# A change to a kernel

A Trainium2 kernel in raw Bass. Each change is traced through the code before it is run; then its result is given, and at the end why.

## The inputs

From the reference program:

~~~python
D_MODEL = 2048
BATCH = 1
SEQ = 256
DEPTH = 1
CHUNK = 64
RET_WIDTH = D_MODEL // 2
ATT_WIDTH = D_MODEL - RET_WIDTH
RET_HEADS = 8
ATT_HEADS = 8
RET_HEAD_DIM = RET_WIDTH // RET_HEADS
ATT_HEAD_DIM = ATT_WIDTH // ATT_HEADS
MIX_WIDTH = RET_WIDTH + ATT_WIDTH
IN_WIDTH = 4 * RET_WIDTH + 3 * ATT_WIDTH
LEFT_CHUNKS = 8
BAND = (LEFT_CHUNKS + 1) * CHUNK
REL_CLIP = 128
REL_SIZE = (CHUNK - 1) + REL_CLIP + 1
D_FF = 4 * D_MODEL
ROPE_BASE = 10000.0
EPS = 1e-6
GN_EPS = 1e-5
kernel_name = "hymba_retention_chunkattn_sqrelu_block"
_drawn_inputs = setup_inputs
def setup_inputs(seed: int = 0) -> dict:
    key = jax.random.key(seed)
    ks = jax.random.split(key, 12)
    f32 = jnp.float32
    nrm = lambda k, shape, scale: jax.random.normal(k, shape, f32) * scale
    return {
        "x": jax.random.normal(ks[0], (BATCH, SEQ, D_MODEL), f32),
        "norm1_g": 1.0 + nrm(ks[1], (DEPTH, D_MODEL), 0.05),
        "w_in": nrm(ks[2], (DEPTH, D_MODEL, IN_WIDTH), D_MODEL ** -0.5),
        "ret_norm_g": 1.0 + nrm(ks[3], (DEPTH, RET_WIDTH), 0.05),
        "q_norm_g": 1.0 + nrm(ks[4], (DEPTH, ATT_HEAD_DIM), 0.05),
        "k_norm_g": 1.0 + nrm(ks[5], (DEPTH, ATT_HEAD_DIM), 0.05),
        "rel_bias": nrm(ks[6], (DEPTH, ATT_HEADS, REL_SIZE), 0.2),
        "w_out": nrm(ks[7], (DEPTH, MIX_WIDTH, D_MODEL), MIX_WIDTH ** -0.5),
        "norm2_g": 1.0 + nrm(ks[8], (DEPTH, D_MODEL), 0.05),
        "w_ff1": nrm(ks[9], (DEPTH, D_MODEL, D_FF), D_MODEL ** -0.5),
        "w_ff2": nrm(ks[10], (DEPTH, D_FF, D_MODEL), D_FF ** -0.5),
    }
def setup_inputs(seed=0):
    import zlib
    import numpy as np
    out = dict(_drawn_inputs(seed))
    spreads = {}
    factors = {'ret_norm_g': 2.876, 'q_norm_g': 8.0, 'k_norm_g': 8.0, 'rel_bias': 3.01}
    for name, (base, spread) in spreads.items():
        noise = np.random.default_rng([zlib.crc32(name.encode()), seed]).standard_normal(out[name].shape)
        drawn = base * np.exp(spread * noise) if base else spread * noise
        out[name] = __import__('jax').numpy.asarray(drawn.astype(out[name].dtype))
    for name, factor in factors.items():
        out[name] = (out[name] * factor).astype(out[name].dtype)
    return out
~~~

## The kernel

This version passes the check below. Parts that the changes do not touch are left out, as marked.

~~~python
from contextlib import ExitStack
import numpy as np
import concourse.bass as bass
from concourse import mybir
P = 128
D_MODEL, SEQ, CHUNK = 2048, 256, 64
HEADS, HD = 8, 128
D_FF = 4 * D_MODEL
REL_CLIP = 128
EPS, GN_EPS = 1e-6, 1e-5
ROPE_BASE = 10000.0
MT = SEQ // P
KT = D_MODEL // P
N_ATT, N_RET, N = 3 * HD, 4 * HD, 512
SLAB_KT = 4
SLABS = KT // SLAB_KT
PIECES = 8
PIECE_KT = KT // PIECES
SLOTS = 4
AHEAD = 2
OUT_GROUPS = D_MODEL // N
WARM_UP = 13
FF_ROUNDS = D_FF // D_MODEL
G_OUT = 2 * HEADS
SCORE_COLS = SEQ + P
G_LAST = G_OUT + OUT_GROUPS - 2
RING = 3
RAW = 5
FORMS = 11
A11, A12, A22, S1, S2N, S3N, S4, REST = 0, 1, 2, 3, 4, 5, 6, 7
PAIRS = 4 * FF_ROUNDS
SLAB_ORDER = []
# ... lines 33 to 37 left out
SLAB_NO = {owner_step: s for s, owner_step in enumerate(SLAB_ORDER)}
MIX_ORDER = list(range(HEADS, 2 * HEADS)) + list(range(HEADS))
GV_NORM1, GV_NORM2, GV_RET, GV_Q, GV_K = 0, KT, 2 * KT, 2 * KT + HEADS, 2 * KT + HEADS + 1
GV = GV_K + 1
def hybrid_block(nc, x, x_cols, w_att, w_ret, w_out, w_up, w_down, gains, rel_windows, rope_cos, rope_sin, decay, out):
    f32, f32r = mybir.dt.float32, mybir.dt.float32r
    ALU, ACT, AX = mybir.AluOpType, mybir.ActivationFunctionType, mybir.AxisListType
    with ExitStack() as ctx:
        def sb(name, shape, dt=f32):
            return ctx.enter_context(nc.sbuf_tensor(name, shape, dt))
        def sem(name):
            return ctx.enter_context(nc.semaphore(name))
        base = (nc.sbuf_base + 31) // 32 * 32
        arena = sb("arena", [P, 204 * 256])
        def at(name, kb, shape, dt=f32):
            return nc.alloc_sbuf_tensor_at(name, shape, dt, offset=base + int(kb * 1024))
        xs = at("xs", 0, [P, MT, D_MODEL])
        hF_hi = at("hF_hi", 16, [P, FORMS, N], f32r)
        hF_lo = at("hF_lo", 38, [P, FORMS, N], f32r)
        dF_hi = at("dF_hi", 60, [P, FORMS, N], f32r)
        dF_lo = at("dF_lo", 82, [P, FORMS, N], f32r)
        w_hi = at("w_hi", 104, [P, RING * SLAB_KT * N], f32r)
        w_lo = at("w_lo", 128, [P, RING * SLAB_KT * N], f32r)
        raw = at("raw", 152, [P, RAW, SLAB_KT * N])
        hid = at("hid", 192, [P, MT, N])
        q1 = at("q1", 196, [P, N])
# ... lines 64 to 119 left out
        r_zn = at("r_zn", 99.5, [P, MT, HD])
        xc = [at("xc0", 200, [P, SLAB_KT * SEQ])[:]]
        xc += [dec[:].rearrange("p h n -> p (h n)")[:, b * SLAB_KT * SEQ:(b + 1) * SLAB_KT * SEQ] for b in range(3)]
        acc = [[ctx.enter_context(nc.psum_tensor(f"acc{p}{m}", [P, N], f32)) for m in range(MT)] for p in range(2)]
        bankA, bankB, bankC, bankD = [ctx.enter_context(nc.psum_tensor(f"bank{b}", [P, N], f32)) for b in "ABCD"]
        bH, bY, bZ, bW = acc[1][0], acc[1][1], acc[0][0], acc[0][1]
        bX, bF, bT = bankC, bankD, [bankA, bankB]
        x_in = [sem(f"x_in{c}") for c in range(OUT_GROUPS)]
        xc_in = [sem(f"xc_in{q}") for q in range(PIECES)]
        half_in = [sem(f"half_in{s}") for s in range(SLABS)]
        gains_in = sem("gains_in")
        rope_in = sem("rope_in")
        decay_in = sem("decay_in")
        xc_hi = sem("xc_hi")
        xc_lo = sem("xc_lo")
        bias_in = sem("bias_in")
        slab_in = [sem(f"slab_in{s}") for s in range(SLABS)]
        hi_done = sem("hi_done")
        lo_done = sem("lo_done")
        piece_used = sem("piece_used")
        m0_done = sem("m0_done")
# ... lines 141 to 196 left out
        half_used = sem("half_used")
        slab_hi = sem("slab_hi")
        slab_lo = sem("slab_lo")
        raw_in = [sem(f"raw_in{r}") for r in range(RAW)]
        summed = sem("summed")
# ... lines 202 to 222 left out
        def piece_cols(n):
            return PIECE_KT * n
        def piece(buffer, q, first, last):
            start = q % SLOTS * PIECE_KT * N
            return buffer[:, start + first:start + last]
        def tile_cols(m):
            return slice(m * P, (m + 1) * P)
        def kind(p):
            return "R" if p < 0 else "UUDD"[p % 4]
        def weights(p):
            if p < 0:
                return w_out, OUT_GROUPS - 2
            g, c = p // 4, 2 * (p % 2)
            return (w_up, 4 * g + c) if kind(p) == "U" else (w_down, 4 * g + c)
        def sources(p):
            order = [(p - 1, "Z1")]
            if p > 0:
                order.append((p - 1, "e"))
            if p < PAIRS:
                order.append((p, "a"))
            order.append((p - 1, "Z2"))
            if p < PAIRS:
                order += [(p, "b"), (p, "d")]
            return order + [(p - 1, "H1"), (p - 1, "H2")]
        LAST_READ = {"a": "P4", "b": "P7", "d": "P3", "e": "Q2"}
        READ_AT = {"Q1": "a", "P5": "a", "P6": "a", "P4": "a", "P7": "b", "P3": "d", "Q2": "e"}
# ... lines 249 to 259 left out
        def slab_no(p, step):
            return SLAB_NO[p, step]
        PLAN = raw_plan()
        def place(p, name):
            if p < 0:
                return 1, ("Z1", "Z2", "H1", "H2").index(name)
            first, second = (3, 2) if kind(p) == "D" else (2, 3)
            return {"a": (0, 0), "b": (1, 0), "e": (0, 1), "d": (1, 1), "Z1": (1, first), "Z2": (1, second),
                    "H1": (0, first), "H2": (0, second)}[name]
        def raw_of(s):
            p, step = SLAB_ORDER[s]
            return PLAN[p, READ_AT.get(step, step)]
        def ring(s):
            return slice((s + 2) % RING * SLAB_KT * N, ((s + 2) % RING + 1) * SLAB_KT * N)
        def up_block(u, n):
            return 8 * (u // 4) + 4 * (u % 4) + n
        def added(p):
            return 2 * OUT_GROUPS + 4 * (2 * (p // 4) + p % 4 - 2)
        def bank_read(engine, p, n):
            if kind(p) == "U":
                engine.wait_ge(relu_ok, up_block(p, n) + 1)
            elif kind(p) == "D":
                engine.wait_ge(acc_read_dve, added(p) + n + 1)
            else:
                engine.wait_ge(acc_read_dve, 2 * (OUT_GROUPS - 2) + n + 1)
        X_FORMS = {"Q1": 1, "P5": 3, "P6": 6, "P7": 6, "P3": 7, "Z1": 9, "Z2": 11}
        D_FORMS = {"Q1": 3, "P5": 4, "P6": 5, "P7": 6, "P3": 7, "Z1": 9, "Z2": 11}
        block = ctx.enter_context(nc.Block())
        @block.sync
        def _(sp):
            def load_slab(g, s, src, n):
                if not isinstance(g, int) or g > 0:
                    sp.wait_ge(lo_done, 8 * g - 8 + 2 * s + 2)
                sp.dma_start(raw[:, s, 0:SLAB_KT * n], src).then_inc(slab_in[s], 16)
            def load_group(g, table, index, n):
                for s in range(SLABS):
                    load_slab(g, s, table[bass.ds(index * (SLABS * P) + s * P, P), :], n)
            half_x, half_w = PIECE_KT * SEQ, PIECE_KT * N_ATT
            x_pieces = x_cols.rearrange("p k t -> p (k t)")
            for q in range(PIECES):
                s, o = q // 2, q % 2
                sp.dma_start(xc[s][:, o * half_x:(o + 1) * half_x],
                             x_pieces[:, q * half_x:(q + 1) * half_x]).then_inc(xc_in[q], 16)
                sp.dma_start(raw[:, s, o * half_w:(o + 1) * half_w],
                             w_att[s * P:(s + 1) * P, o * half_w:(o + 1) * half_w]).then_inc(
                                 slab_in[s] if o else half_in[s], 16)
                if q == 0:
                    sp.dma_start(gv[:], gains).then_inc(gains_in, 16)
            x_rows = x.rearrange("b (m p) d -> p (b m) d", p=P)
            for c in range(OUT_GROUPS):
                sp.dma_start(xs[:, :, c * N:(c + 1) * N], x_rows[:, :, c * N:(c + 1) * N]).then_inc(x_in[c], 16)
                if c == 0:
                    load_slab(1, 0, w_ret[0:P, :], N_RET)
            load_slab(1, 1, w_ret[P:2 * P, :], N_RET)
            load_slab(1, 2, w_ret[2 * P:3 * P, :], N_RET)
            sp.dma_start(bias[:], rel_windows).then_inc(bias_in, 16)
            load_slab(1, 3, w_ret[3 * P:4 * P, :], N_RET)
            sp.dma_start(cosb[:], rope_cos.rearrange("(m p) d -> p m d", p=P)).then_inc(rope_in, 16)
            sp.dma_start(sinb[:], rope_sin.rearrange("(m p) d -> p m d", p=P)).then_inc(rope_in, 16)
            sp.wait_ge(xc_lo, KT // 2)
            sp.dma_start(dec[:], decay).then_inc(decay_in, 16)
            with sp.Fori(1, HEADS) as h:
                load_group(2 * h, w_att, h, N_ATT)
                load_group(2 * h + 1, w_ret, h, N_RET)
            for c in range(OUT_GROUPS - 1):
                load_group(G_OUT + c, w_out, c, N)
            for p in range(PAIRS + 1):
                for owner, name in sources(p):
                    table, first = weights(owner)
                    c, k = place(owner, name)
                    r, _, (after, pieces) = PLAN[owner, name]
                    if pieces:
                        sp.wait_ge(lo_done, 8 * G_LAST + pieces)
                    elif after >= 0:
                        sp.wait_ge(slab_lo, after + 1)
                    row = ((first + c) * SLABS + k) * P
                    sp.dma_start(raw[:, r, :], table[row:row + P, :]).then_inc(raw_in[r], 16)
            out_rows = out.rearrange("b (m p) d -> p (b m) d", p=P)
            for p in (PAIRS - 2, PAIRS - 1):
                for n in range(4):
                    c, m = 2 * (p % 2) + (n < 2), n % 2
                    sp.wait_ge(acc_read_dve, added(p) + n + 1)
                    sp.dma_start(out_rows[:, m, c * N:(c + 1) * N], xs[:, m, c * N:(c + 1) * N]).then_inc(stored, 16)
            sp.wait_ge(stored, 4 * MT * 16)
        @block.gpsimd
        def _(pool):
            nc.gpsimd.memset(neg_half[:], -0.5).then_inc(half_ok, 1)
            nc.gpsimd.memset(ident[:], 0.0).then_inc(zeroed, 1)
            pool.wait_ge(zeroed, 1)
            nc.gpsimd.affine_select(out=ident[:], in_=ident[:], compare_op=ALU.not_equal, fill=1.0, base=0,
                                    pattern=[[-1, P]], channel_multiplier=1).then_inc(ident_ok, 1)
            pool.wait_ge(half_ok, 1)
            pool.wait_ge(me_ok, 1)
            nc.gpsimd.tensor_tensor(rstd1[:], me[:], neg_half[:, 0:MT], ALU.pow).then_inc(rstd1_ok, 1)
            pool.wait_ge(bias_in, 16)
            nc.gpsimd.memset(bias[0:CHUNK, :, P + CHUNK:2 * P], -1e30).then_inc(mask_ok, 1)
            def att_power(h):
                pool.wait_ge(a_ms_ok, h + 1)
                nc.gpsimd.tensor_tensor(a_rs[:], a_ms[:], neg_half[:], ALU.pow).then_inc(a_rs_ok, 1)
            def ret_power(h):
                pool.wait_ge(r_ve_ok, h + 1)
                nc.gpsimd.tensor_tensor(r_rs[:], r_ve[:], neg_half[:, 0:MT], ALU.pow).then_inc(r_rs_ok, 1)
            with pool.Fori(0, HEADS) as h:
                att_power(h)
                ret_power(h)
            def add_slabs(p):
                table, first = weights(p)
                pool.wait_ge(summed, 2 * p + 1)
                row = ((first + 1) * SLABS + 1) * P
                nc.gpsimd.dma_start(raw[:, PLAN[p, "b"][0], :], table[row:row + P, :],
                                    accum_op=ALU.add).then_inc(b_summed, 16)
                pool.wait_ge(slab_lo, slab_no(p, "P6") + 1)
                row = (first * SLABS + 1) * P
                nc.gpsimd.dma_start(raw[:, PLAN[p, "a"][0], :], table[row:row + P, :],
                                    accum_op=ALU.add).then_inc(e_summed, 16)
            add_slabs(0)
            pool.wait_ge(me2_ok, 1)
            nc.gpsimd.tensor_tensor(rstd2[:], me2[:], neg_half[:, 0:MT], ALU.pow).then_inc(rstd2_ok, 1)
            for p in range(1, PAIRS):
                add_slabs(p)
        @block.tensor
        def _(pe):
            def group(g, par, hi, lo, order, n, acc_free, work):
                for j in range(PIECES):
                    pe.wait_ge(lo_done, 8 * g + j + 1)
                    for m in range(MT):
                        if j == 0:
                            acc_free(m)
                        for t in range(PIECE_KT):
                            k = order[PIECE_KT * j + t]
                            first, last = (j == 0 and t == 0), (j == PIECES - 1 and t == PIECE_KT - 1)
                            wh = piece(w_hi, j, t * n, (t + 1) * n)
                            wl = piece(w_lo, j, t * n, (t + 1) * n)
                            o = acc[par][m][:, 0:n]
                            nc.tensor.matmul(o, hi[:, k, tile_cols(m)], wh, start=first, stop=False)
                            nc.tensor.matmul(o, hi[:, k, tile_cols(m)], wl, start=False, stop=False)
                            mm = nc.tensor.matmul(o, lo[:, k, tile_cols(m)], wh, start=False, stop=last)
                        if j == PIECES - 1 and m == 0:
                            mm.then_inc(m0_done, 1)
                    mm.then_inc(piece_used, 1)
                    for f in work.get(j, ()):
                        f()
            def free_by_act(groups):
                return lambda m: pe.wait_ge(acc_read_act, 2 * groups + m + 1)
            def free_by_dve(groups):
                return lambda m: pe.wait_ge(acc_read_dve, 2 * groups + m + 1)
            def unused(m):
                pass
            def att_T(h):
                pe.wait_ge(a_qk_ok, h + 1)
                for m in range(MT):
                    nc.tensor.transpose(bankA[:, tile_cols(m)], a_qk[:, m, 0:HD], ident[:])
                for m in range(MT):
                    mm = nc.tensor.transpose(bankB[:, tile_cols(m)], a_qk[:, m, HD:2 * HD], ident[:])
                mm.then_inc(a_T, 1)
            def att_scores(h):
                pe.wait_ge(a_qT_ok, h + 1)
                pe.wait_ge(a_kT_ok, h + 1)
                nc.tensor.matmul(bankC[:, 0:P], a_qT[:, 0:P], a_kT[:, 0:P], start=True, stop=True)
                nc.tensor.matmul(bankC[:, P:P + SEQ], a_qT[:, P:SEQ], a_kT[:, 0:SEQ],
                                 start=True, stop=True).then_inc(a_scores, 1)
            def att_PT(h):
                pe.wait_ge(a_p_ok, h + 1)
                for b in range(3):
                    mm = nc.tensor.transpose(bankD[:, b * P:(b + 1) * P], a_p[:, b * P:(b + 1) * P], ident[:])
                mm.then_inc(a_PT, 1)
            def att_pv(h):
                pe.wait_ge(a_pT_ok, h + 1)
                nc.tensor.matmul(bankC[:, 0:SEQ], ap_[:, 0, 2 * HD:3 * HD], a_pT[:, 0:SEQ], start=True, stop=False)
                nc.tensor.matmul(bankC[:, P:SEQ], ap_[:, 1, 2 * HD:3 * HD], a_pT[:, SEQ:SEQ + P],
                                 start=False, stop=True).then_inc(a_pv, 1)
            def ret_T(h):
                pe.wait_ge(r_qk_ok, h + 1)
                for m in range(MT):
                    nc.tensor.transpose(bankA[:, tile_cols(m)], r_qk[:, m, 0:HD], ident[:])
                for m in range(MT):
                    mm = nc.tensor.transpose(bankB[:, tile_cols(m)], r_qk[:, m, HD:2 * HD], ident[:])
                mm.then_inc(r_T, 1)
            def ret_scores(h):
                pe.wait_ge(r_qT_ok, h + 1)
                pe.wait_ge(r_kT_ok, h + 1)
                nc.tensor.matmul(bankD[:, 0:SEQ], r_kT[:, 0:P], r_qT[:, 0:SEQ], start=True, stop=True)
                nc.tensor.matmul(bankD[:, SEQ:SEQ + P], r_kT[:, P:SEQ], r_qT[:, P:SEQ],
                                 start=True, stop=True).then_inc(r_scores, 1)
            def ret_y(h):
                pe.wait_ge(r_sT_ok, h + 1)
                v = [rp[:, m, 2 * HD:3 * HD] for m in range(MT)]
                nc.tensor.matmul(bankC[:, 0:P], r_sT[:, 0:P], v[0], start=True, stop=True)
                nc.tensor.matmul(bankC[:, P:SEQ], r_sT[:, P:SEQ], v[0], start=True, stop=False)
                nc.tensor.matmul(bankC[:, P:SEQ], r_sT[:, SEQ:SEQ + P], v[1], start=False, stop=True).then_inc(r_y, 1)
            def ret_ZT(h):
                pe.wait_ge(r_zn_ok, h + 1)
                for m in range(MT):
                    mm = nc.tensor.transpose(bankA[:, tile_cols(m)], r_zn[:, m, :], ident[:])
                mm.then_inc(r_ZT, 1)
            def att_work(h):
                return {4: [lambda: att_T(h)], 5: [lambda: att_scores(h)], 7: [lambda: att_PT(h)]}
            def ret_work(h):
                return {0: [lambda: att_pv(h)], 3: [lambda: ret_T(h)], 4: [lambda: ret_scores(h)],
                        5: [lambda: ret_y(h)], 7: [lambda: ret_ZT(h)]}
            in_order = list(range(KT))
            pe.wait_ge(ident_ok, 1)
            for _ in range(WARM_UP):
                nc.tensor.matmul(bankD[:, 0:P], ident[:], ident[:], start=True, stop=True)
            group(0, 0, hT_hi, hT_lo, in_order, N_ATT, unused, {})
            group(1, 1, hT_hi, hT_lo, in_order, N_RET, unused, att_work(0))
            group(2, 0, hT_hi, hT_lo, in_order, N_ATT, free_by_act(0), ret_work(0))
            with pe.Fori(1, HEADS - 1) as i:
                group(2 * i + 1, 1, hT_hi, hT_lo, in_order, N_RET, free_by_act(2 * i - 1), att_work(i))
                group(2 * i + 2, 0, hT_hi, hT_lo, in_order, N_ATT, free_by_act(2 * i), ret_work(i))
            group(G_OUT - 1, 1, hT_hi, hT_lo, in_order, N_RET, free_by_act(G_OUT - 3), att_work(HEADS - 1))
            work = ret_work(HEADS - 1)
            work = {0: work[0], 1: work[3], 2: work[4], 3: work[5],
                    5: work[7] + [lambda: pe.wait_ge(r_mix_lo, HEADS - 1)],
                    6: [lambda: pe.wait_ge(r_mix_lo, HEADS)]}
            work[1] = work[1] + [lambda: pe.wait_ge(a_mix_lo, HEADS)]
            def x_blocks(c):
                pe.wait_ge(acc_read_dve, 2 * (c + 1))
                for m in range(MT):
                    n = 2 * c + m
                    if n >= 2:
                        pe.wait_ge(x_stage, n - 1)
                    for t in range(SLAB_KT):
                        mm = nc.tensor.transpose(bT[m][:, tile_cols(t)], xs[:, m, c * N + t * P:c * N + (t + 1) * P],
                                                 ident[:])
                    mm.then_inc(x_tr, 1)
            for c in range(OUT_GROUPS - 1):
                free = [free_by_act(G_OUT - 2), free_by_act(G_OUT - 1), free_by_dve(0)][c]
                group(G_OUT + c, c % 2, zT_hi, zT_lo, MIX_ORDER, N, free,
                      work if c == 0 else {1: [lambda: x_blocks(c - 1)]})
            def product(p, step, form, bank, first=False):
                hi, lo = (hF_hi, hF_lo) if kind(p) == "U" else (dF_hi, dF_lo)
                if step in X_FORMS and kind(p) == "U":
                    pe.wait_ge(hF_lo_ok, X_FORMS[step])
                elif step in D_FORMS and kind(p) == "D":
                    pe.wait_ge(dF_lo_ok, FORMS * (p // 4) + D_FORMS[step])
                s = slab_no(p, step)
                pe.wait_ge(slab_lo, s + 1)
                wh, wl = w_hi[:, ring(s)], w_lo[:, ring(s)]
                for t in range(SLAB_KT):
                    cols = slice(t * N, (t + 1) * N)
                    nc.tensor.matmul(bank[:], hi[:, form, tile_cols(t)], wh[:, cols], start=first and t == 0, stop=False,
                                     skip_group_check=True)
                    nc.tensor.matmul(bank[:], hi[:, form, tile_cols(t)], wl[:, cols], start=False, stop=False,
                                     skip_group_check=True)
                    mm = nc.tensor.matmul(bank[:], lo[:, form, tile_cols(t)], wh[:, cols], start=False,
                                          stop=t == SLAB_KT - 1, skip_group_check=True)
                mm.then_inc(slab_used, 1)
            def rest(p, step, banks, closes=False, between=None):
                hi, lo = (hF_hi, hF_lo) if kind(p) == "U" else (dF_hi, dF_lo)
                if step in X_FORMS and kind(p) == "U":
                    pe.wait_ge(hF_lo_ok, X_FORMS[step])
                elif step in D_FORMS and kind(p) == "D":
                    pe.wait_ge(dF_lo_ok, FORMS * (p // 4) + D_FORMS[step])
                form = REST + (0 if place(p, step)[1] == 2 else MT)
                s = slab_no(p, step)
                pe.wait_ge(slab_lo, s + 1)
                wh, wl = w_hi[:, ring(s)], w_lo[:, ring(s)]
                for m in range(MT):
                    if step == "Z1" and m == 1:
                        pe.wait_ge(w_seed, p + 1)
                    for t in range(SLAB_KT):
                        cols = slice(t * N, (t + 1) * N)
                        nc.tensor.matmul(banks[m][:], hi[:, form + m, tile_cols(t)], wh[:, cols], start=False, stop=False,
                                         skip_group_check=True)
                        nc.tensor.matmul(banks[m][:], hi[:, form + m, tile_cols(t)], wl[:, cols], start=False, stop=False,
                                         skip_group_check=True)
                        mm = nc.tensor.matmul(banks[m][:], lo[:, form + m, tile_cols(t)], wh[:, cols], start=False,
                                              stop=t == SLAB_KT - 1, skip_group_check=True)
                    if m == 0 and closes:
                        mm.then_inc(half_used, 1)
                    if m == 0 and between:
                        between()
                mm.then_inc(slab_used, 1)
            def rest_out(step, j):
                s = slab_no(-1, step)
                pe.wait_ge(slab_lo, s + 1)
                wh, wl = w_hi[:, ring(s)], w_lo[:, ring(s)]
                for m in range(MT):
                    if j == 0:
                        pe.wait_ge(acc_read_dve, 2 * (OUT_GROUPS - 3) + m + 1)
                    bank = (bH, bY)[m]
                    for t in range(SLAB_KT):
                        k = MIX_ORDER[SLAB_KT * j + t]
                        cols = slice(t * N, (t + 1) * N)
                        nc.tensor.matmul(bank[:], zT_hi[:, k, tile_cols(m)], wh[:, cols], start=j == 0 and t == 0, stop=False,
                                         skip_group_check=True)
                        nc.tensor.matmul(bank[:], zT_hi[:, k, tile_cols(m)], wl[:, cols], start=False, stop=False,
                                         skip_group_check=True)
                        mm = nc.tensor.matmul(bank[:], zT_lo[:, k, tile_cols(m)], wh[:, cols], start=False,
                                              stop=t == SLAB_KT - 1, skip_group_check=True)
                    if j == SLABS - 1 and m == 0:
                        mm.then_inc(half_used, 1)
                mm.then_inc(slab_used, 1)
            def hid_blocks(u, second):
                g = u // 4
                for m in range(MT):
                    n = 4 * (u % 4) + 2 * second + m
                    pe.wait_ge(hid_ok, 8 * g + n + 1)
                    if n < 2 and g == 0:
                        pe.wait_ge(x_stage, 2 * OUT_GROUPS)
                    elif n < 2:
                        pe.wait_ge(dF_lo_ok, FORMS * g)
                    elif n < 6:
                        pe.wait_ge(d_stage, 4 * g + n - 1)
                    else:
                        pe.wait_ge(dF_lo_ok, FORMS * g + 8 + n - 6)
                    for t in range(SLAB_KT):
                        mm = nc.tensor.transpose(bT[m][:, tile_cols(t)], hid[:, m, t * P:(t + 1) * P], ident[:])
                    mm.then_inc(hid_tr, 1)
            for p in range(PAIRS + 1):
                prev, live = p - 1, p < PAIRS
                was_up = kind(prev) == "U"
                if prev < 0:
                    rest_out("Z1", 0)
                else:
                    rest(prev, "Z1", (bZ, bW), between=(lambda: hid_blocks(p - 2, 1)) if kind(p - 2) == "U" else None)
                    pe.wait_ge(h_seed, p)
                    product(prev, "Q2", A12, bH)
                if live:
                    product(p, "Q1", A11, bX, first=True)
                if prev < 0:
                    x_blocks(OUT_GROUPS - 2)
                    rest_out("Z2", 1)
                else:
                    rest(prev, "Z2", (bZ, bW), closes=True)
                    pe.wait_ge(y_seed, p)
                    product(prev, "P4", A22, bY)
                if live:
                    if p > 0:
                        pe.wait_ge(p5_ok, p)
                    product(p, "P5", S1, bF, first=True)
                if prev < 0:
                    rest_out("H1", 2)
                else:
                    rest(prev, "H1", (bH, bY))
                if live:
                    pe.wait_ge(q1_ok, p + 1)
                    product(p, "P6", S2N, bX)
                if was_up:
                    hid_blocks(prev, 0)
                if prev < 0:
                    rest_out("H2", 3)
                else:
                    rest(prev, "H2", (bH, bY), closes=True)
                if live:
                    pe.wait_ge(z_seed, p + 1)
                    product(p, "P7", S3N, bX)
                    product(p, "P3", S4, bZ)
                if prev < 0:
                    x_blocks(OUT_GROUPS - 1)
        @block.scalar
        def _(act):
            def hi_piece(g, q, n):
                if isinstance(g, int) and g == 0:
                    act.wait_ge(slab_in[q // 2] if q % 2 else half_in[q // 2], 16)
                elif q % 2 == 0:
                    act.wait_ge(slab_in[q // 2], 16 * g + 16)
                if not isinstance(g, int) or 8 * g + q >= SLOTS:
                    act.wait_ge(piece_used, 8 * g + q + 1 - SLOTS)
                nc.scalar.activation(piece(w_hi, q, 0, PIECE_KT * n),
                                     raw[:, q // 2, (q % 2) * PIECE_KT * n:(q % 2 + 1) * PIECE_KT * n],
                                     ACT.Copy).then_inc(hi_done, 1)
            def group(g, n, n_next, work):
                for j in range(PIECES):
                    if j + AHEAD < PIECES:
                        hi_piece(g, j + AHEAD, n)
                    elif n_next:
                        hi_piece(g + 1, j + AHEAD - PIECES, n_next)
                    for f in work.get(j, ()):
                        f()
            def evacuate(g, par, m, dst, func, scale):
                if m == 0:
                    act.wait_ge(m0_done, g + 1)
                else:
                    act.wait_ge(piece_used, 8 * g + 8)
                n = dst.shape[-1]
                nc.scalar.activation(dst, acc[par][m][:, 0:n], func, scale=scale).then_inc(acc_read_act, 1)
            def att_proj(h):
                act.wait_ge(rstd1_ok, 1)
                for m in range(MT):
                    evacuate(2 * h, 0, m, ap_[:, m, :], ACT.Copy, rstd1[:, m:m + 1])
            def att_squares(h):
                act.wait_ge(acc_read_act, 4 * h + 2)
                for m in range(MT):
                    for s in range(2):
                        i = 2 * m + s
                        ins = nc.scalar.activation(junk[:, i * HD:(i + 1) * HD], ap_[:, m, s * HD:(s + 1) * HD],
                                                   ACT.Square, scale=HD ** -0.5, accum_out=a_ss[:, i:i + 1])
                ins.then_inc(a_ss_ok, 1)
            def att_qT(h):
                act.wait_ge(a_T, h + 1)
                nc.scalar.activation(a_qT[:], bankA[:, 0:SEQ], ACT.Copy, scale=gq[:, 0:1]).then_inc(a_qT_ok, 1)
            def att_exp(h):
                act.wait_ge(a_nmx_ok, h + 1)
                nc.scalar.activation(a_e[:, 0:P], a_s[:, 0:P], ACT.Exp, bias=a_nmx[:, 0:1], accum_out=a_sum[:, 0:1])
                nc.scalar.activation(a_e[:, P:P + SEQ], a_s[:, P:P + SEQ], ACT.Exp, bias=a_nmx[:, 1:2],
                                     accum_out=a_sum[:, 1:2]).then_inc(a_exp_ok, 1)
            def att_pT(h):
                act.wait_ge(a_PT, h + 1)
                nc.scalar.activation(a_pT[:], bankD[:, 0:SCORE_COLS], ACT.Copy).then_inc(a_pT_ok, 1)
            def att_mix(h):
                act.wait_ge(a_pv, h + 1)
                nc.scalar.activation(zT_hi[:, HEADS + h, :], bankC[:, 0:SEQ], ACT.Copy).then_inc(a_mix_hi, 1)
            def ret_proj(h):
                for m in range(MT):
                    evacuate(2 * h + 1, 1, m, rp[:, m, :], ACT.Copy, rstd1[:, m:m + 1])
            def ret_exp(h):
                act.wait_ge(acc_read_act, 4 * h + 4)
                nc.scalar.activation(r_eg[:], rp[:, :, 3 * HD:4 * HD], ACT.Exp, scale=-1.0).then_inc(r_eg_ok, 1)
            def ret_qT(h):
                act.wait_ge(r_T, h + 1)
                nc.scalar.activation(r_qT[:], bankA[:, 0:SEQ], ACT.Copy).then_inc(r_qT_ok, 1)
            def ret_scale(h):
                act.wait_ge(r_z_ok, h + 1)
                act.wait_ge(r_rs_ok, h + 1)
                for m in range(MT):
                    ins = nc.scalar.activation(r_zn[:, m, :], r_z[:, m, :], ACT.Copy, scale=r_rs[:, m:m + 1])
                ins.then_inc(r_zn_ok, 1)
            def ret_mix(h):
                act.wait_ge(r_ZT, h + 1)
                nc.scalar.activation(zT_hi[:, h, :], bankA[:, 0:SEQ], ACT.Copy,
                                     scale=gv[:, bass.ds(h + GV_RET, 1)]).then_inc(r_mix_hi, 1)
            def att_work(h):
                return {0: [lambda: att_proj(h)], 1: [lambda: att_squares(h)], 4: [lambda: att_qT(h)],
                        6: [lambda: att_exp(h)], 7: [lambda: att_pT(h)]}
            def ret_work(h):
                return {0: [lambda: ret_proj(h), lambda: att_mix(h)], 2: [lambda: ret_exp(h)],
                        3: [lambda: ret_qT(h)], 6: [lambda: ret_scale(h)], 7: [lambda: ret_mix(h)]}
            def x_hi(e):
                act.wait_ge(xc_in[e], 16)
                for k in range(2 * e, 2 * e + 2):
                    ins = nc.scalar.activation(hT_hi[:, k, :], xc[e // 2][:, (k % SLAB_KT) * SEQ:(k % SLAB_KT + 1) * SEQ],
                                               ACT.Copy, scale=gv[:, GV_NORM1 + k:GV_NORM1 + k + 1])
                ins.then_inc(xc_hi, 1)
            act.wait_ge(half_ok, 1)
            nc.scalar.activation(a_nmx[:], neg_half[:, 0:MT], ACT.Exp)
            act.wait_ge(gains_in, 16)
            for e in range(AHEAD):
                x_hi(e)
                hi_piece(0, e, N_ATT)
            work = {j: [lambda e=j + AHEAD: x_hi(e)] for j in range(PIECES - AHEAD)}
            def squares(m, c, sums, before, spare=junk[:]):
                if before:
                    act.wait_ge(squared, before)
                nc.scalar.activation(spare, xs[:, m, c * N:(c + 1) * N], ACT.Square, scale=D_MODEL ** -0.5,
                                     accum_out=sums[:, m, c:c + 1]).then_inc(squared, 1)
            def x_squares():
                for c in range(OUT_GROUPS):
                    act.wait_ge(x_in[c], 16)
                    squares(0, c, ss, c)
            work[PIECES - 1] = [x_squares]
            group(0, N_ATT, N_RET, work)
            act.wait_ge(gq_ok, 1)
# ... lines 714 to 720 left out
            def hi_slab(s):
# ... lines 722 to 739 left out
                elif s >= RING:
                    act.wait_ge(slab_used, s - RING + 1)
                nc.scalar.activation(w_hi[:, ring(s)], raw[:, r, :], ACT.Copy).then_inc(slab_hi, 1)
            def x_hi_of(form, src):
                nc.scalar.activation(hF_hi[:, form, :], src, ACT.Copy).then_inc(hF_hi_ok, 1)
            def x_forms_first():
                act.wait_ge(x_stage, 1)
                x_hi_of(A11, sx[:, 0, :])
                act.wait_ge(x_mix, 1)
                x_hi_of(S3N, sx[:, 4, :])
            def x_forms_second():
                act.wait_ge(x_mix, 2)
                x_hi_of(S1, sx[:, 1, :])
            def x_forms_third():
                act.wait_ge(x_stage, 4)
                x_hi_of(A12, sx[:, 2, :])
                x_hi_of(A22, sx[:, 3, :])
            def x_forms_fourth():
                act.wait_ge(x_mix, 3)
                x_hi_of(S2N, sx[:, 0, :])
                act.wait_ge(x_mix, 4)
                x_hi_of(S4, sx[:, 2, :])
            def x_rest(c):
                for m in range(MT):
                    act.wait_ge(x_stage, 2 * c + m + 1)
                    x_hi_of(REST + 2 * (c - 2) + m, sx[:, 3 + m if c == 2 else m, :])
            def stream_squares(c):
                act.wait_ge(acc_read_dve, 2 * c + 2)
                for m in range(MT):
                    squares(m, c, ss2, OUT_GROUPS + MT * c + m, hid[:, 0, :])
# ... lines 770 to 782 left out
            def square(u, n):
                act.wait_ge(relu_ok, up_block(u, n) + 1)
                nc.scalar.activation(hid[:, n % 2, :], hid[:, n % 2, :], ACT.Square).then_inc(hid_ok, 1)
            def keep_q1(p):
                act.wait_ge(slab_used, slab_no(p, "Q1") + 1)
                if p > 0:
                    act.wait_ge(h_seed, p)
                nc.scalar.activation(q1[:], bX[:], ACT.Copy).then_inc(q1_ok, 1)
            def keep_p5(p):
                act.wait_ge(slab_used, slab_no(p, "P5") + 1)
                if p > 0:
                    act.wait_ge(w_seed, p)
                nc.scalar.activation(p5[:], bF[:], ACT.Copy).then_inc(p5_ok, 1)
            def seed_h(p):
                act.wait_ge(q1_ok, p + 1)
                bank_read(act, p - 1, 2)
                nc.scalar.activation(bH[:], q1[:], ACT.Copy).then_inc(h_seed, 1)
            def seed_y(p):
                act.wait_ge(slab_used, slab_no(p, "P7") + 1)
                bank_read(act, p - 1, 3)
                nc.scalar.activation(bY[:], bX[:], ACT.Copy).then_inc(y_seed, 1)
            def stage(u, n, form=None):
                act.wait_ge(hid_tr, up_block(u, n) + 1)
                if form is not None:
                    d_hi(form, bT[n % 2][:])
                nc.scalar.activation(sd[:, (2, 3, 0, 1)[n], :], bT[n % 2][:], ACT.Copy).then_inc(d_stage, 1)
            def d_hi(form, src):
                nc.scalar.activation(dF_hi[:, form, :], src, ACT.Copy).then_inc(dF_hi_ok, 1)
            def d_rest(u, n):
                act.wait_ge(hid_tr, up_block(u, n) + 1)
                d_hi(REST + (2, 3, 0, 1)[n], bT[n % 2][:])
            for p in range(PAIRS + 1):
                prev, s = p - 1, slab_no(p - 1, "Z1")
                live, was_up = p < PAIRS, kind(prev) == "U"
                held_first, held_second = p >= 2 and p % 4 == 2, p >= 2 and p % 4 == 3
                g = (p - 2) // 4
                if p == 0:
# ... lines 820 to 894 left out
        def _(dve):
            def lo_piece(g, q, n):
                dve.wait_ge(hi_done, 8 * g + q + 1)
                nc.vector.tensor_tensor(piece(w_lo, q, 0, PIECE_KT * n),
                                        raw[:, q // 2, (q % 2) * PIECE_KT * n:(q % 2 + 1) * PIECE_KT * n],
                                        piece(w_hi, q, 0, PIECE_KT * n).bitcast(f32),
                                        ALU.subtract).then_inc(lo_done, 1)
            def group(g, n, n_next, work):
                for j in range(PIECES):
                    if j + AHEAD < PIECES:
                        lo_piece(g, j + AHEAD, n)
                    elif n_next:
                        lo_piece(g + 1, j + AHEAD - PIECES, n_next)
                    for f in work.get(j, ()):
                        f()
            def att_mean_squares(h):
                dve.wait_ge(a_ss_ok, h + 1)
                nc.vector.tensor_scalar(a_ms[:], a_ss[:], EPS, None, ALU.add).then_inc(a_ms_ok, 1)
# ... lines 913 to 920 left out
            def att_kT(h):
                dve.wait_ge(a_T, h + 1)
                nc.vector.tensor_scalar(a_kT[:], bankB[:, 0:SEQ], gv[:, GV_K:GV_K + 1], None,
                                        ALU.mult).then_inc(a_kT_ok, 1)
# ... lines 925 to 935 left out
            def att_probs(h):
                dve.wait_ge(a_exp_ok, h + 1)
                nc.vector.reciprocal(a_rc[:], a_sum[:]).then_inc(a_rc_ok, 1)
                dve.wait_ge(a_rc_ok, h + 1)
                nc.vector.tensor_scalar(a_p[:, 0:P], a_e[:, 0:P], a_rc[:, 0:1], None, ALU.mult)
                nc.vector.tensor_scalar(a_p[:, P:P + SEQ], a_e[:, P:P + SEQ], a_rc[:, 1:2], None,
                                        ALU.mult).then_inc(a_p_ok, 1)
            def att_mix(h):
                dve.wait_ge(a_mix_hi, h + 1)
                nc.vector.tensor_tensor(zT_lo[:, HEADS + h, :], bankC[:, 0:SEQ],
                                        zT_hi[:, HEADS + h, :].bitcast(f32), ALU.subtract).then_inc(a_mix_lo, 1)
# ... lines 947 to 960 left out
            def ret_rotated(h):
                dve.wait_ge(r_cs_ok, h + 1)
                nc.vector.tensor_tensor(r_qk[:], r_c[:], r_s[:], ALU.add).then_inc(r_qk_ok, 1)
            def ret_kT(h):
                dve.wait_ge(r_T, h + 1)
                nc.vector.tensor_copy(r_kT[:], bankB[:, 0:SEQ]).then_inc(r_kT_ok, 1)
            def ret_sigmoid(h):
                dve.wait_ge(r_eg_ok, h + 1)
                nc.vector.tensor_scalar(r_eg1[:], r_eg[:], 1.0, None, ALU.add).then_inc(r_eg1_ok, 1)
                dve.wait_ge(r_eg1_ok, h + 1)
                nc.vector.reciprocal(r_sg[:], r_eg1[:]).then_inc(r_sg_ok, 1)
            def ret_decay(h):
                dve.wait_ge(decay_in, 16)
                dve.wait_ge(r_scores, h + 1)
                nc.vector.tensor_tensor(r_sT[:], bankD[:, 0:SCORE_COLS],
                                        dec[:, bass.ds(h, 1), :].rearrange("p a k -> p (a k)"),
                                        ALU.mult).then_inc(r_sT_ok, 1)
            def ret_norm(h):
                dve.wait_ge(r_y, h + 1)
                for m in range(MT):
                    ins = nc.vector.bn_stats(r_st[:, m, :], bankC[:, tile_cols(m)])
                ins.then_inc(r_st_ok, 1)
                dve.wait_ge(r_sg_ok, h + 1)
# ... lines 984 to 991 left out
                for m in range(MT):
                    ins = nc.vector.scalar_tensor_tensor(out=r_z[:, m, :], in0=bankC[:, tile_cols(m)],
                                                         scalar=r_mv[:, m, 0:1], in1=r_gate[:, m, :],
                                                         op0=ALU.subtract, op1=ALU.mult)
                ins.then_inc(r_z_ok, 1)
            def ret_mix(h):
                dve.wait_ge(r_mix_hi, h + 1)
                nc.vector.scalar_tensor_tensor(out=zT_lo[:, h, :], in0=bankA[:, 0:SEQ],
                                               scalar=gv[:, bass.ds(h + GV_RET, 1)],
                                               in1=zT_hi[:, h, :].bitcast(f32),
                                               op0=ALU.mult, op1=ALU.subtract).then_inc(r_mix_lo, 1)
            def att_work(h):
                return {2: [lambda: att_mean_squares(h)], 3: [lambda: att_norm(h)], 4: [lambda: att_kT(h)],
                        5: [lambda: att_bias_max(h)], 6: [lambda: att_probs(h)]}
            def ret_work(h):
                return {0: [lambda: att_mix(h)], 1: [lambda: ret_rotate(h)], 2: [lambda: ret_rotated(h)],
                        3: [lambda: ret_kT(h), lambda: ret_sigmoid(h)], 4: [lambda: ret_decay(h)],
                        5: [lambda: ret_norm(h)], 7: [lambda: ret_mix(h)]}
            def x_lo(e):
                dve.wait_ge(xc_hi, e + 1)
                for k in range(2 * e, 2 * e + 2):
                    ins = nc.vector.scalar_tensor_tensor(
                        out=hT_lo[:, k, :], in0=xc[e // 2][:, (k % SLAB_KT) * SEQ:(k % SLAB_KT + 1) * SEQ],
                        scalar=gv[:, GV_NORM1 + k:GV_NORM1 + k + 1], in1=hT_hi[:, k, :].bitcast(f32),
                        op0=ALU.mult, op1=ALU.subtract)
                ins.then_inc(xc_lo, 1)
# ... lines 1018 to 1022 left out
            def x_mean_squares():
                for c in range(OUT_GROUPS):
                    dve.wait_ge(x_in[c], 16)
                    cols = xs[:, 1, c * N:(c + 1) * N]
                    nc.vector.tensor_tensor_reduce(rp[:, c % MT, :], cols, cols, 1.0 / D_MODEL, 0.0,
                                                   ALU.mult, ALU.add, ss[:, 1, c:c + 1]).then_inc(squared_dve, 1)
                    if c:
# ... lines 1030 to 1034 left out
                nc.vector.tensor_scalar(me[:], ms[:], EPS, None, ALU.add).then_inc(me_ok, 1)
            for j in range(PIECES):
                if j + AHEAD < PIECES:
                    x_lo(j + AHEAD)
                    lo_piece(0, j + AHEAD, N_ATT)
                else:
                    lo_piece(1, j + AHEAD - PIECES, N_RET)
            x_mean_squares()
            with dve.Fori(0, HEADS - 1) as i:
# ... lines 1044 to 1048 left out
            group(G_OUT, N, N, work)
            def add_to_stream(g, par, c):
                for m in range(MT):
                    if m == 0:
                        dve.wait_ge(m0_done, g + 1)
                    else:
                        dve.wait_ge(piece_used, 8 * g + 8)
                    cols = xs[:, m, c * N:(c + 1) * N]
                    nc.vector.tensor_tensor(cols, acc[par][m][:], cols, ALU.add).then_inc(acc_read_dve, 1)
            def lo_slab(s):
                if s >= len(SLAB_ORDER):
                    return
                r = raw_of(s)[0]
                dve.wait_ge(slab_hi, s + 1)
                nc.vector.tensor_tensor(w_lo[:, ring(s)], raw[:, r, :], w_hi[:, ring(s)].bitcast(f32),
                                        ALU.subtract).then_inc(slab_lo, 1)
            def sum_slabs(p, into, other, fresh):
                r, q = PLAN[p, into][0], PLAN[p, other][0]
                for name in fresh:
                    dve.wait_ge(raw_in[PLAN[p, name][0]], PLAN[p, name][1])
                nc.vector.tensor_tensor(raw[:, r, :], raw[:, r, :], raw[:, q, :], ALU.add).then_inc(summed, 1)
            def x_stage_block(n, slot):
                c, m = n // 2, n % 2
                dve.wait_ge(x_tr, n + 1)
                gain = gv[:, GV_NORM2 + SLAB_KT * c:GV_NORM2 + SLAB_KT * (c + 1)].rearrange("p (k t) -> p k t", t=1)
                nc.vector.tensor_tensor(sx[:, slot, :].rearrange("p (k t) -> p k t", k=SLAB_KT),
                                        bT[m][:].rearrange("p (k t) -> p k t", k=SLAB_KT),
                                        gain.to_broadcast([P, SLAB_KT, P]), ALU.mult).then_inc(x_stage, 1)
            def x_lo_of(n, form, slot):
                dve.wait_ge(hF_hi_ok, n)
                nc.vector.tensor_tensor(hF_lo[:, form, :], sx[:, slot, :], hF_hi[:, form, :].bitcast(f32),
                                        ALU.subtract).then_inc(hF_lo_ok, 1)
            def x_mix_of(dst, a, b, op):
                nc.vector.tensor_tensor(sx[:, dst, :], sx[:, a, :], sx[:, b, :], op).then_inc(x_mix, 1)
            def x_forms_first():
                x_stage_block(0, 0)
                x_stage_block(1, 1)
                dve.wait_ge(x_stage, 2)
                x_mix_of(4, 0, 1, ALU.subtract)
                x_lo_of(1, A11, 0)
                x_lo_of(2, S3N, 4)
            def x_forms_second():
                x_stage_block(2, 2)
                x_stage_block(3, 3)
                dve.wait_ge(x_stage, 4)
                x_mix_of(1, 1, 3, ALU.subtract)
            def x_forms_third():
                x_lo_of(3, S1, 1)
                x_lo_of(4, A12, 2)
                x_lo_of(5, A22, 3)
            def x_forms_fourth():
                dve.wait_ge(x_mix, 2)
                x_mix_of(0, 1, 0, ALU.subtract)
                dve.wait_ge(x_mix, 3)
                x_mix_of(2, 2, 0, ALU.add)
                x_lo_of(6, S2N, 0)
                x_lo_of(7, S4, 2)
            def x_stage_rest(c):
                for m in range(MT):
                    x_stage_block(2 * c + m, 3 + m if c == 2 else m)
            def x_rest(c):
                for m in range(MT):
                    x_lo_of(8 + 2 * (c - 2) + m, REST + 2 * (c - 2) + m, 3 + m if c == 2 else m)
# ... lines 1112 to 1115 left out
            def stream_mean_squares():
                dve.wait_ge(squared, OUT_GROUPS + MT * OUT_GROUPS)
                nc.vector.tensor_reduce(ms2[:], ss2[:], AX.X, ALU.add).then_inc(ms2_ok, 1)
                dve.wait_ge(ms2_ok, 1)
                nc.vector.tensor_scalar(me2[:], ms2[:], EPS, None, ALU.add).then_inc(me2_ok, 1)
            def add_bank(p, n):
# ... lines 1122 to 1125 left out
                c = 2 * (p % 2) + (n < 2) if p >= 0 else OUT_GROUPS - 1
                cols = xs[:, n % 2, c * N:(c + 1) * N]
                nc.vector.tensor_tensor(cols, (bZ, bW, bH, bY)[n][:], cols, ALU.add).then_inc(acc_read_dve, 1)
            def seed_z(p):
                dve.wait_ge(p5_ok, p + 1)
                dve.wait_ge(slab_used, slab_no(p, "P6") + 1)
                bank_read(dve, p - 1, 0)
                nc.vector.tensor_tensor(bZ[:], p5[:], bX[:], ALU.subtract).then_inc(z_seed, 1)
            def seed_w(p):
                dve.wait_ge(y_seed, p + 1)
                bank_read(dve, p - 1, 1)
                nc.vector.tensor_tensor(bW[:], p5[:], bX[:], ALU.subtract).then_inc(w_seed, 1)
            def d_lo(g, n, form, src):
                dve.wait_ge(dF_hi_ok, FORMS * g + n)
                nc.vector.tensor_tensor(dF_lo[:, form, :], src, dF_hi[:, form, :].bitcast(f32),
                                        ALU.subtract).then_inc(dF_lo_ok, 1)
            def d_mix_of(dst, a, b, op):
                nc.vector.tensor_tensor(dst, a, b, op).then_inc(d_mix, 1)
            for p in range(PAIRS + 1):
                prev, s = p - 1, slab_no(p - 1, "Z1")
                live, was_down = p < PAIRS, kind(prev) == "D"
                held_first, held_second = p >= 2 and p % 4 == 2, p >= 2 and p % 4 == 3
                g = (p - 2) // 4
                if p == 0:
# ... lines 1150 to 1229 left out
def tables():
# ... lines 1231 to 1239 left out
    return np.concatenate([cos, cos], 1), np.concatenate([-sin, sin], 1), np.ascontiguousarray(decay, dtype=f32)
def slabs(w, order=range(KT)):
    t = w.reshape(KT, P, -1)[list(order)].reshape(SLABS, SLAB_KT, P, -1)
    return t.transpose(0, 2, 1, 3).reshape(SLABS * P, -1)
def kernel(x, norm1_g, w_in, ret_norm_g, q_norm_g, k_norm_g, rel_bias, w_out, norm2_g, w_ff1, w_ff2):
# ... lines 1245 to 1247 left out
    w = np.asarray(w_in)[0].reshape(D_MODEL, 7, HEADS, HD)
    head = lambda first, last, h: w[:, first:last, h, :].reshape(D_MODEL, -1)
    up, down = np.asarray(w_ff1)[0], np.asarray(w_ff2)[0]
    vectors = [np.asarray(v)[0].reshape(-1, P).T for v in (norm1_g, norm2_g, ret_norm_g, q_norm_g, k_norm_g)]
# ... lines 1252 to 1269 left out
    }
    nc = bacc.Bacc("TRN2", target_bir_lowering=False, num_devices=1)
    arrays = {f"in_{n}": np.ascontiguousarray(a) for n, a in arrays.items()}
    args = [nc.dram_tensor(n, a.shape, mybir.dt.from_np(a.dtype), kind="ExternalInput").ap()
            for n, a in arrays.items()]
    args.append(nc.dram_tensor("out", x.shape, mybir.dt.from_np(x.dtype), kind="ExternalOutput").ap())
# ... lines 1276 to 1278 left out
~~~

## The check

Each version is built for the chip and then run in the instruction-level simulator with its race detector on. The run must end, and the outputs must be finite and agree with the reference within bounds. A version can fail by a data race, a semaphore race, a deadlock, NaN or inf, wrong values, a read of memory that it has not written, or a refusal by the build. The simulator fills memory that was never written with NaN and refuses most reads of bytes that still belong to an earlier tile.

## Change 1, to the kernel above

~~~diff
--- before.py
+++ after.py
@@ -381,17 +381,24 @@
         def _(pe):
             def group(g, par, hi, lo, order, n, acc_free, work):
                 for j in range(PIECES):
-                    pe.wait_ge(lo_done, 8 * g + j + 1)
+                    pe.wait_ge(hi_done, 8 * g + j + 1)
+                    if isinstance(g, int) and g == 0:
+                        pe.wait_ge(xc_hi, j + 1)
                     for m in range(MT):
                         if j == 0:
                             acc_free(m)
                         for t in range(PIECE_KT):
                             k = order[PIECE_KT * j + t]
-                            first, last = (j == 0 and t == 0), (j == PIECES - 1 and t == PIECE_KT - 1)
+                            nc.tensor.matmul(acc[par][m][:, 0:n], hi[:, k, tile_cols(m)],
+                                             piece(w_hi, j, t * n, (t + 1) * n), start=j == 0 and t == 0, stop=False)
+                    pe.wait_ge(lo_done, 8 * g + j + 1)
+                    for m in range(MT):
+                        for t in range(PIECE_KT):
+                            k = order[PIECE_KT * j + t]
+                            last = j == PIECES - 1 and t == PIECE_KT - 1
                             wh = piece(w_hi, j, t * n, (t + 1) * n)
                             wl = piece(w_lo, j, t * n, (t + 1) * n)
                             o = acc[par][m][:, 0:n]
-                            nc.tensor.matmul(o, hi[:, k, tile_cols(m)], wh, start=first, stop=False)
                             nc.tensor.matmul(o, hi[:, k, tile_cols(m)], wl, start=False, stop=False)
                             mm = nc.tensor.matmul(o, lo[:, k, tile_cols(m)], wh, start=False, stop=last)
                         if j == PIECES - 1 and m == 0:
@@ -494,15 +501,18 @@
                 elif step in D_FORMS and kind(p) == "D":
                     pe.wait_ge(dF_lo_ok, FORMS * (p // 4) + D_FORMS[step])
                 s = slab_no(p, step)
-                pe.wait_ge(slab_lo, s + 1)
+                pe.wait_ge(slab_hi, s + 1)
                 wh, wl = w_hi[:, ring(s)], w_lo[:, ring(s)]
                 for t in range(SLAB_KT):
                     cols = slice(t * N, (t + 1) * N)
                     nc.tensor.matmul(bank[:], hi[:, form, tile_cols(t)], wh[:, cols], start=first and t == 0, stop=False,
                                      skip_group_check=True)
-                    nc.tensor.matmul(bank[:], hi[:, form, tile_cols(t)], wl[:, cols], start=False, stop=False,
+                    nc.tensor.matmul(bank[:], lo[:, form, tile_cols(t)], wh[:, cols], start=False, stop=False,
                                      skip_group_check=True)
-                    mm = nc.tensor.matmul(bank[:], lo[:, form, tile_cols(t)], wh[:, cols], start=False,
+                pe.wait_ge(slab_lo, s + 1)
+                for t in range(SLAB_KT):
+                    cols = slice(t * N, (t + 1) * N)
+                    mm = nc.tensor.matmul(bank[:], hi[:, form, tile_cols(t)], wl[:, cols], start=False,
                                           stop=t == SLAB_KT - 1, skip_group_check=True)
                 mm.then_inc(slab_used, 1)
             def rest(p, step, banks, closes=False, between=None):
~~~

### Trace

1. Diff inventory.
 - Hunk 1a, `group`: the wait on `lo_done` at the top of each piece becomes one on `hi_done`. For integer g equal to 0, a wait on `xc_hi` is added.
 - Hunk 1b: the hi×wh matmuls for both m move ahead of the `lo_done` wait. The hi×wl and lo×wh matmuls follow it, into `acc[par][m]`.
 - Hunk 2, `product`: `slab_lo` becomes `slab_hi`. hi×wh and lo×wh run first, then `slab_lo` is waited for, then hi×wl runs with the stop flag and `slab_used`.

2. Does `hi_done >= 8g+j+1` mean that piece j of `w_hi` is written? `hi_piece` ends with `.then_inc(hi_done, 1)`, one per piece in order. ACT issues pieces 0 and 1 of group 0 first, then `hi_piece(0, j + AHEAD)`, then group 1's pieces 0 and 1 at j=6 and 7. Piece (0,0) gives 1, (0,7) gives 8 and (1,0) gives 9. In a loop trip with g=3, j=4, the wait is for 29, the count after piece (3,4). `lo_piece` already waits for the same number. The increment sits on the activation that writes the bytes, so it is a completion signal.

3. Can ACT overwrite `w_hi` while the later lo×wh matmuls still read it? `hi_piece` waits for `piece_used >= 8g+q+1-SLOTS`. `mm.then_inc(piece_used, 1)` still sits on the last matmul of the second m loop. The Trainium skill (TensorE) states that matmuls complete in program order, so that increment covers the earlier hi×wh reads. `w_lo` is guarded through `hi_done`, which follows the same `piece_used` wait.

4. Is `hT_hi` written before group 0's early reads? Piece j reads k=2j and 2j+1, and `x_hi(e)` writes k=2e and 2e+1. In ACT's group 0, `hi_piece(0, j+2)` precedes `x_hi(j+2)`, so `hi_done` alone would not cover it. The added `pe.wait_ge(xc_hi, j + 1)` does: j=0 needs 1 (k=0,1), j=3 needs 4 (k=6,7), j=7 needs 8 (k=14,15). The increment is on the second of two activations in a strict FIFO, and DVE's `x_lo` consumes it at the same count. Group 1 and later run on a PE that has already seen 8.

5. Is `hT_lo` still safe? Its reads come after `lo_done >= j+1`, and DVE runs `x_lo(e)` before `lo_piece(0, e)` in the printed loop. The first two calls fall in left-out lines 1018-1022. The position of the lo reads relative to that wait has not changed.

6. Group 16 reads `zT_hi` rather than `hT_hi`, and gets no added wait. What orders it?
 - Pieces j=0 to 3 read k=8 to 15, attention heads 0 to 7. Heads 0 to 3 are read at j=0,1. ACT's `att_mix(h)` raises `a_mix_hi`, and DVE's `att_mix(h)` waits for it before `ret_decay(h)` raises `r_sT_ok`. PE's `ret_y(h)` waits for `r_sT_ok`. By the end of group 14, PE has therefore been ordered after heads 0 to 6 by cross-engine semaphores.
 - Head 7 is read at j=3. `work[1]` ends with `pe.wait_ge(a_mix_lo, HEADS)`, which precedes j=2.
 - Pieces j=4,5 read retention heads 0 to 3. DVE's `ret_mix(h)` waits for `r_mix_hi`, and DVE's later `att_kT` and `ret_kT` increments for the next head, on which PE waits, come after it.
 - Heads 4 and 5 at j=6 follow the wait for `r_mix_lo` 7. Heads 6 and 7 at j=7 follow the wait for 8.
 No early hi read precedes its writer.

7. Could the earlier `acc` writes land on a bank still being read? `acc_free(m)` remains in front of the first matmul of each m at j=0. For g=2, `free_by_act(0)` waits for 1 and 2, group 0's two evacuations. For g=16, the waits are for 29 and 30. For g=18, `free_by_dve(0)` waits for 1 and 2, the adds of group 16. Groups 0 and 1 meet fresh banks.

8. Does the new position of `acc_free(1)` make a cycle? It now precedes the lo matmuls of m=0 of the same group. The counted reader evacuates the group two earlier, and waits only for that group's `m0_done` or `piece_used`. Nothing in it waits for the current group. `lo_done` and `xc_hi` likewise need only earlier pieces: `x_hi(j)` follows `hi_piece(0, j)`, which needs `piece_used` j-3.

9. Are start, stop and `m0_done` right? The start flag falls on j=0, t=0, once per m, on two different banks, so neither `first_mm` clears the other's bits. Both groups were already open together across pieces. At j=7 the m=0 increment follows every m=0 matmul, including the early ones. After it PE writes only the other bank while ACT or DVE reads `acc[par][0]`. `mm` is assigned in the second loop before either increment.

10. Hunk 2: does `slab_hi >= s+1` cover `w_hi[:, ring(s)]`? The increment sits on the activation that writes that ring slot, and `lo_slab` uses the same count. Part of `hi_slab` is left out, but its printed end shows the ring guard `slab_used >= s-RING+1` and the increment. `slab_used` is still on the final matmul, so the slot's reuse waits for all three passes. `w_lo` is read after `slab_lo`.

11. Does moving lo×wh forward reach an unwritten form? The `hF_lo_ok` and `dF_lo_ok` waits stay above both passes. P4 and Q2 have no entry, but PE has by then waited at P6/P7 for 6 forms, or 5 and 6 for D. In the U order A11, S3N, S1, A12, A22 their forms lie within the first five. The D order is in left-out lines, but the waits are unchanged and precede both orders.

12. Did `slab_lo` also free a bank for the first write?
 - Q1 restarts bX: the preceding `rest(prev, "Z1")` waits for `w_seed` p, after `seed_w` read bX, and `seed_w` itself follows `y_seed`.
 - P5 restarts bF: `p5_ok` p is waited for. At p=0, bankD's readers finished before `a_pT_ok` and `r_sT_ok`.
 - P6 waits for `q1_ok`; P7 and P3 wait for `z_seed`; Q2 waits for `h_seed`; P4 waits for `y_seed`.
 - At p=0, Q1's bankC was released by `r_mix_lo` 8.
 Each is an explicit wait independent of `slab_lo`.

13. Values: each product still sums hi·wh, hi·wl and lo·wh once per t, with one start at t=0 when `first`. Only fp32 summation order changes. No operand changes memory or dtype, and no space is added.

14. Weighing: the riskiest new access is the early hi read. In group 0 the `xc_hi` wait closes it, and in group 16 the `r_sT_ok` chain and the `work` waits do. No fault was found; a pass is forecast, with small doubt from the left-out lines.

Verdict before the run: it passes the check (chance of passing: 91 in 100).

### Result

The version passed the check. It also gave the right result on a Trainium2 chip.

## Why change 1 passed

A near version failed with a data race:

~~~text
RaceCondition: Single-core race (core 0)
READ(hT_hi_63) without proper synchronization with prior op WRITE(hT_hi_63) which is Activation instruction #9, but this READ is only synchronized with Activation instructions through #8.
Prior Instruction I-5541 : ACT Activation wait:S[xc_in2]>=16 out=[dt.float32r@hT_hi_63_set+1024:[[4096, 128], [1, 256]]] in=[dt.float32@dec_65_set:[[3072, 128], [1, 256]], 0, dt.float32@gv_set+4:[[42, 128], [1, 1]], 0] func=ActivationFunctionType.Copy 
[cut]
~~~

From that version to this one:

~~~diff
--- before.py
+++ after.py
@@ -383,4 +383,6 @@
                 for j in range(PIECES):
                     pe.wait_ge(hi_done, 8 * g + j + 1)
+                    if isinstance(g, int) and g == 0:
+                        pe.wait_ge(xc_hi, j + 1)
                     for m in range(MT):
                         if j == 0:
~~~

The fragile place is group 0, where PE now starts its hi×wh matmuls on `hi_done` instead of `lo_done`. In the starting kernel `lo_done` also covered `hT_hi`: DVE runs `x_lo(e)`, which waits for `xc_hi`, before `lo_piece(0, e)`. `hi_done` does not give that cover, because ACT issues `hi_piece(0, j + AHEAD)` before `x_hi(j + AHEAD)`. The line that closes it is `pe.wait_ge(xc_hi, j + 1)`.

The near version lacks it, and its message fits a count from the code. On ACT, instruction 1 is the `a_nmx` Exp, 2 and 3 are `x_hi(0)`, 4 is piece 0, 5 and 6 are `x_hi(1)`, 7 is piece 1, 8 is piece 2, and 9 is the first half of `x_hi(2)`. Element offset 1024 is k=4, and `xc_in2` is e=2. At j=2 PE waits for `hi_done` 3, raised by #8, so nothing orders its read after #9. The printed part of the message does not name the reading instruction; it is likely the early hi×wh matmul at k=4. With the line, PE waits for `xc_hi` 3, raised by the second activation of `x_hi(2)`.

The rule, from code and message: a count covers only instructions up to the one that raises it.

The trace in hindsight. Step 4 decided it: it found that `hi_done` alone misses `x_hi` and that `xc_hi` closes the gap, which the near run and this version's pass confirm. Step 8 is false in part: "`x_hi(j)` follows `hi_piece(0, j)`, which needs `piece_used` j-3". For j=0 and 1 `x_hi` comes first, and in group 0 `hi_piece` waits on `piece_used` only from q=4. The step also says that the counted reader "waits only for that group's `m0_done` or `piece_used`", but `att_proj` first has `act.wait_ge(rstd1_ok, 1)`, which Pool raises once, after `me_ok`. The absence of a cycle still stands.

Steps 5, 10 and 11 leaned partly on left-out lines (`x_lo`'s first calls, most of `hi_slab`, the D form order). The pass settles those for the simulated run, and the chip's right result is reported separately.

To carry over. When a consumer's wait moves to an earlier semaphore, list every buffer the old wait covered through the producer's chain, and check the issue order on the new semaphore's engine for each one.
